# A change to a kernel

A Trainium2 kernel in raw Bass. Each change is traced through the code before it is run; then its result is given, and at the end why.

## The inputs

From the reference program:

~~~python
D_MODEL = 1024
BATCH = 1
SEQ = 128
DEPTH = 2
DEC_BATCH = 1
DEC_SEQ = 512
PAST_LEN = 128
GRID_W = 64
D_MIX = D_MODEL
D_ATTN = D_MIX // 2
D_CONV = D_MIX - D_ATTN
N_HEADS = 4
HEAD_DIM = D_ATTN // (2 * N_HEADS)
V_DIM = 2 * HEAD_DIM
CONV_W = 3
D_FF = 2816
ROPE_BASE = 10000.0
EPS = 1e-6
Q_BLOCK = 128
N_MOD = 6
D_IN = 3 * D_ATTN + 3 * D_CONV
SPLITS = (D_ATTN, 2 * D_ATTN, 3 * D_ATTN, 3 * D_ATTN + D_CONV, 3 * D_ATTN + 2 * D_CONV)
kernel_name = 'hybrid_diffattn_shortconv_dit_step'
_drawn_inputs = setup_inputs
def setup_inputs(seed: int = 0) -> dict:
    key = jax.random.key(seed)
    ks = jax.random.split(key, 24)
    f32 = jnp.float32
    nrm = lambda k, shape, s: jax.random.normal(k, shape, f32) * s
    return {
        'x_prompt': nrm(ks[0], (BATCH, SEQ, D_MODEL), 1.0),
        'x_sample': nrm(ks[1], (DEC_BATCH, DEC_SEQ, D_MODEL), 1.0),
        'cache_k': nrm(ks[2], (DEC_BATCH, DEPTH, PAST_LEN, N_HEADS, 2, HEAD_DIM), 1.0),
        'cache_v': nrm(ks[3], (DEC_BATCH, DEPTH, PAST_LEN, N_HEADS, V_DIM), 1.0),
        'c': nrm(ks[4], (DEC_BATCH, D_MODEL), 1.0),
        'c_ctx': nrm(ks[5], (D_MODEL,), 1.0),
        'w_mod': nrm(ks[6], (DEPTH, D_MODEL, N_MOD * D_MODEL), D_MODEL ** -0.5),
        'b_mod': nrm(ks[7], (DEPTH, N_MOD * D_MODEL), 0.02),
        'norm1_g': 1.0 + nrm(ks[8], (DEPTH, D_MODEL), 0.02),
        'w_in': nrm(ks[9], (DEPTH, D_MODEL, D_IN), D_MODEL ** -0.5),
        'q_norm_g': 1.0 + nrm(ks[10], (DEPTH, HEAD_DIM), 0.02),
        'k_norm_g': 1.0 + nrm(ks[11], (DEPTH, HEAD_DIM), 0.02),
        'lambda_q1': nrm(ks[12], (DEPTH, HEAD_DIM), 0.1),
        'lambda_k1': nrm(ks[13], (DEPTH, HEAD_DIM), 0.1),
        'lambda_q2': nrm(ks[14], (DEPTH, HEAD_DIM), 0.1),
        'lambda_k2': nrm(ks[15], (DEPTH, HEAD_DIM), 0.1),
        'subln_g': 1.0 + nrm(ks[16], (DEPTH, V_DIM), 0.02),
        'conv_w': nrm(ks[17], (DEPTH, CONV_W, D_CONV), CONV_W ** -0.5),
        'conv_norm_g': 1.0 + nrm(ks[18], (DEPTH, D_CONV), 0.02),
        'w_out': nrm(ks[19], (DEPTH, D_MIX, D_MODEL), D_MIX ** -0.5),
        'norm2_g': 1.0 + nrm(ks[20], (DEPTH, D_MODEL), 0.02),
        'w_up': nrm(ks[21], (DEPTH, D_MODEL, 2 * D_FF), D_MODEL ** -0.5),
        'ffn_conv_w': nrm(ks[22], (DEPTH, CONV_W, 2 * D_FF), CONV_W ** -0.5),
        'w_down': nrm(ks[23], (DEPTH, D_FF, D_MODEL), D_FF ** -0.5),
    }
def setup_inputs(seed=0):
    import zlib
    import numpy as np
    out = dict(_drawn_inputs(seed))
    spreads = {}
    factors = {'norm1_g': 2.932,
     'q_norm_g': 8.0,
     'lambda_q1': 3.171,
     'lambda_q2': 4.166,
     'lambda_k2': 5.615,
     'subln_g': 6.35,
     'conv_norm_g': 5.401,
     'norm2_g': 3.163}
    for name, (base, spread) in spreads.items():
        noise = np.random.default_rng([zlib.crc32(name.encode()), seed]).standard_normal(out[name].shape)
        drawn = base * np.exp(spread * noise) if base else spread * noise
        out[name] = __import__('jax').numpy.asarray(drawn.astype(out[name].dtype))
    for name, factor in factors.items():
        out[name] = (out[name] * factor).astype(out[name].dtype)
    return out
~~~

## The kernel

This version passes the check below. Parts that the changes do not touch are left out, as marked.

~~~python
import math
from contextlib import ExitStack
import concourse.bass as bass
import numpy as np
from concourse import mybir
F32 = mybir.dt.float32
F32R = mybir.dt.float32r
ALU = mybir.AluOpType
ACT = mybir.ActivationFunctionType
AX = mybir.AxisListType
ds = bass.ds
P = 128
D = 1024
KT = D // P
DEPTH = 2
SEQ, DEC, PAST = 128, 512, 128
NH, HD, VD = 4, 64, 128
D_ATTN = D_CONV = 512
# ... lines 19 to 24 left out
T = 644
HALF = T // 2
C_PROMPT, C_SAMPLE = 1, 130
TOK_TILES = [C_PROMPT] + [C_SAMPLE + P * i for i in range(DEC // P)]
NT = len(TOK_TILES)
# ... lines 30 to 32 left out
N_KEY = PAST + DEC
TILE_SEQ = [0] + [1] * (DEC // P)
K_PROMPT, K_PAST, K_SAMPLE = 0, SEQ, SEQ + PAST
UC = 256
SLOT = KT * UC
CHUNKS = [12, 10]
CH0 = [0, 12]
Q_U, C_U, O_U = 0, 6, 12
UP_U = [16, 36]
DN_U = [28, 46]
# ... lines 43 to 45 left out
MOD_LAYER = 24
# ... lines 47 to 49 left out
NORM1, MIXN, NORM2 = NT * KT, 2 * 4, 2 * KT
# ... lines 51 to 53 left out
def load_order():
    mod = [("mod", j) for j in range(MOD_LAYER)]
    split = [("split", n) for n in range(UP_U[0] + 2)]
    order = split[0:2] + mod[0:4] + split[2:4]
# ... lines 58 to 66 stand in the diff
def mod_raw(j):
    return ORDER.index(("mod", j))
V_BMOD, V_N1, V_N2, V_CONV, V_CNG, V_SUB, V_FFN = 0, 48, 56, 64, 76, 80, 128
V_ROWS0 = 81
V_FT = 2 * FF // P
V_N = V_FFN + 3 * V_FT
# ... lines 73 to 78 stand in the diff
                norm2_g, w_up, ffn_conv_w, w_down, ident_in, rope_in, y_prompt, y_sample, new_k, new_v):
    ctx = ExitStack()
    with ctx:
        def sb(name, shape, dt=F32, scope=None):
# ... lines 83 to 86 left out
        h_hi = sb("h_hi", [P, KT, T], F32R)
        h_lo = sb("h_lo", [P, KT, T], F32R)
        raw = sb("raw", [P, 2, SLOT])
        w_hi = sb("w_hi", [P, 2, SLOT], F32R)
        w_lo = sb("w_lo", [P, 2, SLOT], F32R)
        rb = sb("rb", [P, T])
        ssq = sb("ssq", [P, T])
        sq = sb("sq", [P, T])
        tmp = sb("tmp", [P, 2, T])
        ident = sb("ident", [P, P])
        ones = sb("ones", [P, P])
# ... lines 98 to 130 left out
        kc = sb("kc", [P, D_ATTN], scope=prep)
        prep.close()
        stage = ExitStack()
        xin = sb("xin", [P, NT, D], scope=stage)
# ... lines 135 to 143 left out
        g_hi = sb("g_hi", [P, CHUNKS[0] * T], F32R, scope=mlp)
        g_lo = sb("g_lo", [P, CHUNKS[0] * T], F32R, scope=mlp)
# ... lines 146 to 155 left out
        ps = ctx.enter_context(nc.psum_tensor("ps", [P, 8, 512], F32))
# ... lines 157 to 164 left out
        split_full = [sem("split_full0"), sem("split_full1")]
        unit_done = [sem("unit_done0"), sem("unit_done1")]
        mod_used = sem("mod_used")
        row_read, modT_full, mod_ready = sem("row_read"), sem("modT_full"), sem("mod_ready")
        c_in, small_in, ffn_in, x_in, kv_in, out_done = (
# ... lines 170 to 172 left out
        sq_added, y_out = sem("sq_added"), sem("y_out")
# ... lines 174 to 177 left out
        x_ready, sq_ready, ssq_ready = sem("x_ready"), sem("sq_ready"), sem("ssq_ready")
        stat_full, rms_ready = sem("stat_full"), sem("rms_ready")
        tmp_ready, hh_ready, h_ready = sem("tmp_ready"), sem("hh_ready"), sem("h_ready")
        qkv_full, qkv_read, qsq_ready, qsum_ready, qrms_ready, qk_ready, qkT_full, qkT_read, v_ready = (
# ... lines 182 to 188 left out
        orms_ready, on_ready, oT_full, oT_hi, oT_read, mix_ready = (
            sem(s) for s in ("orms_ready", "on_ready", "oT_full", "oT_hi", "oT_read", "mix_ready"))
        out_full = sem("out_full")
        up_read, taps_ready, silu_ready, gm_ready, gh_ready, g_ready = (
            sem(s) for s in ("up_read", "taps_ready", "silu_ready", "gm_ready", "gh_ready", "g_ready"))
        dn_read = sem("dn_read")
        yT_full, yT_read = sem("yT_full"), sem("yT_read")
# ... lines 196 to 198 left out
        def usable(l, n):
            return l * SPLIT_SLOT + n // 2 + 2
        def landed(l, r):
            return 32 * (RAW_PRE + 1) + l * (32 * RAW_SLOT) + 32 * (r // 2)
        def apart(eng):
            eng.sem_inc(spacer, 1)
# ... lines 205 to 210 left out
        def _(sp):
            def load(b, src, t0, tiles, cols, width):
                hf = tiles // 2
                dst = raw[:, b, 0:tiles * width].rearrange("p (t n) -> p t n", n=width)
# ... lines 215 to 221 left out
            with sp.Fori(0, DEPTH) as l:
# ... lines 223 to 236 left out
                def up_unit(b, j):
                    dst = raw[:, b, :].rearrange("p (s t n) -> p s t n", s=2, n=P)
# ... lines 239 to 262 left out
                with sp.Fori(0, CHUNKS[0] // 2 - 2) as i:
                    for b in range(2):
                        sp.wait_ge(split_full[b], l * SPLIT_SLOT + ((UP_U[0] + 2) // 2 + 2) + i)
                        up_unit(b, 2 * i + (4 + b))
                for c in range(2):
                    if c == 1:
                        with sp.Fori(0, CHUNKS[1] // 2) as i:
                            for b in range(2):
                                sp.wait_ge(split_full[b], l * SPLIT_SLOT + (UP_U[1] // 2 + 1) + i)
                                up_unit(b, 2 * i + (CH0[1] + b))
                    with sp.Fori(0, 4) as i:
# ... lines 274 to 284 stand in the diff
            cv = cache_v.rearrange("b l p h e -> p (b l) (h e)")
            nk = new_k.rearrange("b l p h s d -> p (b l) (h s d)")
            nv = new_v.rearrange("b l p h e -> p (b l) (h e)")
            with pool.Fori(0, DEPTH) as l:
                pool.wait_ge(stat_full, 3 * l + 1)
                pool.dma_start(kc[:, :], ck[:, ds(l, 1), :].rearrange("p a n -> p (a n)")).then_inc(kv_in, 16)
                pool.dma_start(v[:, 1, :], cv[:, ds(l, 1), :].rearrange("p a n -> p (a n)")).then_inc(kv_in, 16)
                pool.wait_ge(qk_ready, 2 * NT * l + NT + 1)
                apart(pool)
                pool.dma_start(nk[:, ds(l, 1), :].rearrange("p a n -> p (a n)"), qn[:, 0, :]).then_inc(nk_out, 16)
                pool.wait_ge(v_ready, NT * l + 1)
                apart(pool)
# ... lines 297 to 302 stand in the diff
            def gemm(out, b, kt, width, col, mov_hi, mov_lo, first=True, last=True):
                wh = w_hi[:, b, 0:kt * width].rearrange("p (t n) -> p t n", n=width)
                wl = w_lo[:, b, 0:kt * width].rearrange("p (t n) -> p t n", n=width)
                for k in range(kt):
                    mm(out, wh[:, k, col:col + P], mov_hi(k), start=first and k == 0, stop=False)
# ... lines 308 to 310 left out
            def mod_sum(l, h, u, b, landed_at):
                pe.wait_ge(raw_full[b], landed_at)
                if u == 0:
                    if l is not None:
                        pe.wait_ge(mod_ready, MOD_LAYER_G * l + h + MOD_PRE_G)
                    elif h:
                        pe.wait_ge(mod_ready, h)
                wu = raw[:, b, :].rearrange("p (t n) -> p t n", n=UC)
                for part in range(2):
                    for q in range(4):
                        k = 4 * part + q
                        ins = mm(ps[QUAD * q:QUAD * (q + 1), 7, u * UC:(u + 1) * UC], cT[:, k, :], wu[:, k, :],
                                 start=part == 0, stop=part == 1)
                ins.then_inc(mod_used, 1)
            def mod_turn(l, h):
                if l is None:
                    pe.wait_ge(row_read, h + 1)
                else:
                    pe.wait_ge(row_read, MOD_LAYER_G * l + h + (MOD_PRE_G + 1))
                    apart(pe)
                for t in range(4):
                    ins = mm(ps[:, 7, 2 * t:2 * t + 2], mod_row[:, t * P:(t + 1) * P], sel[:, :],
                             start=True, stop=True)
# ... lines 334 to 341 stand in the diff
            def pre_sum(h):
                for u in range(2):
                    mod_sum(None, h, u, u, 32 * (h + 1))
            def x_sample(ks):
                for k in ks:
# ... lines 347 to 355 left out
            nc.tensor.transpose(ps[:, 0, 0:P], crow[:, :], ident[:, :]).then_inc(setup_full, 1)
# ... lines 357 to 372 left out
            mm(ps[:, 4, :], ones[0:1, :], brow[0:1, 0:512], start=True, stop=True).then_inc(setup_full, 1)
            mm(ps[:, 5, 0:256], ones[0:1, :], brow[0:1, 512:768], start=True, stop=True).then_inc(setup_full, 1)
# ... lines 375 to 377 left out
            mod_turn(None, 1)
            x_sample(range(3, 5))
            pre_sum(2)
            x_sample(range(5, KT))
            mod_turn(None, 2)
            pre_sum(3)
            mod_turn(None, 3)
            with pe.Fori(0, DEPTH) as l:
                stat(l, 0)
                def qkv_unit(b, t, c0, signal, follow=False):
                    col = TOK_TILES[t]
                    wh = w_hi[:, b, :].rearrange("p (t n) -> p t n", n=UC)
                    wl = w_lo[:, b, :].rearrange("p (t n) -> p t n", n=UC)
                    out = ps[:, t, c0:c0 + UC]
                    for k in range(KT):
                        if follow:
                            pe.wait_ge(h_ready, (NORM1 + NORM2) * l + (t * KT + k + 1))
                        mm(out, h_hi[:, k, col:col + P], wh[:, k, :], start=k == 0, stop=False)
                        mm(out, h_hi[:, k, col:col + P], wl[:, k, :], start=False, stop=False)
                        ins = mm(out, h_lo[:, k, col:col + P], wh[:, k, :], start=False, stop=k == KT - 1)
                    if t == NT - 1:
# ... lines 399 to 409 stand in the diff
                        mod_turn(l, h - 1)
                    elif t % 2:
                        slot = b if u == 0 else 1 - b
# ... lines 413 to 418 stand in the diff
                        pe.wait_ge(split_full[1], usable(l, 1))
                    qkv_unit(b, t, b * UC, b == 1, follow=b == 0)
                    if (b, t) == (1, 0):
                        mod_sum(l, 0, 0, 0, landed(l, mod_raw(0)))
                    elif (b, t) == (1, 1):
                        mod_sum(l, 0, 1, 1, landed(l, mod_raw(1)))
                    elif (b, t) == (0, 2):
                        mod_turn(l, 0)
                    elif (b, t) == (0, 3):
                        mod_sum(l, 1, 0, 0, landed(l, mod_raw(2)))
                    elif (b, t) == (0, 4):
                        mod_sum(l, 1, 1, 1, landed(l, mod_raw(3)))
                with pe.Fori(1, 3) as p:
                    pe.wait_ge(split_full[0], l * SPLIT_SLOT + 2 + p)
                    for t in range(NT):
# ... lines 434 to 442 left out
                        ins.then_inc(qkT_full, 1)
                    pe.wait_ge(split_full[1], l * SPLIT_SLOT + 2 + p)
# ... lines 445 to 462 left out
                def qk_scores(i):
# ... lines 464 to 468 left out
                    for s in range(2):
                        if t == 0:
                            parts, k0 = [(0, SEQ)], K_PROMPT
                        else:
                            parts, k0 = ([(512, N_KEY), (0, 512)], [(384, N_KEY), (0, 384)])[s], K_PAST
# ... lines 474 to 515 left out
                for t in range(NT):
                    for hd in range(NH):
                        ins = nc.tensor.transpose(ps[:, 2 + t, hd * P:(hd + 1) * P], o[:, hd * NT + t, :],
                                                  ident[:, :])
# ... lines 520 to 561 stand in the diff
                        for s in range(2):
                            out = ps[:, 4 * b + 2 * s + h, 0:HALF]
# ... lines 564 to 582 stand in the diff
                pe.wait_ge(up_read, 22 * l + 2)
                up_half(1, 0)
                mod_turn(l, 11)
                pe.wait_ge(mod_ready, MOD_LAYER_G * l + (MOD_PRE_G + MOD_LAYER_G))
                apart(pe)
# ... lines 588 to 646 stand in the diff
            def rows(l, h):
                act.wait_ge(mod_used, 2 * h + 2 if l is None else MOD_LAYER * l + (MOD_PRE + 2 * h + 2))
                A(mod_row[:, :], ps[:, 7, :], ACT.Copy).then_inc(row_read, 1)
            act.wait_ge(const_ready, 1)
            act.dma_start(crow[0:KT, :], c_ctx.rearrange("(t n) -> t n", n=P)).then_inc(c_in, 16)
            act.dma_start(crow[KT:2 * KT, :], c_sample.rearrange("b (t n) -> (b t) n", n=P)).then_inc(c_in, 16)
            act.dma_start(ident[:, :], ident_in).then_inc(c_in, 16)
            act.dma_start(xin[:, 0, :], x_prompt[0]).then_inc(x_in, 16)
            act.dma_start(xin[:, 1:NT, :], x_sample[0].rearrange("(t p) n -> p t n", p=P)).then_inc(x_in, 16)
            act.wait_ge(c_in, 48)
            A(crow[:, :], crow[:, :], ACT.Silu).then_inc(silu_c, 1)
# ... lines 658 to 668 left out
            for dst, src in small:
                act.dma_start(dst, src).then_inc(small_in, 16)
# ... lines 671 to 674 left out
            rows(None, 0)
            act.wait_ge(lam_ready, 1)
            A(lam_s[:, :], lam_s[:, :], ACT.Exp).then_inc(lam_exp, 1)
            rows(None, 1)
            for k in range(KT):
# ... lines 680 to 686 stand in the diff
            with act.Fori(0, DEPTH) as l:
                def split_hi(n, i=None, size=SLOT):
                    b = n % 2
                    act.wait_ge(raw_full[b], at(landed(l, raw_of(n)), i, 32))
                    act.wait_ge(unit_done[b], at(l * SPLIT_SLOT + (n // 2 + 1), i))
                    A(w_hi[:, b, 0:size], raw[:, b, 0:size], ACT.Copy).then_inc(hi_done[b], 1)
                def rms(which, scale):
                    act.wait_ge(stat_full, 3 * l + (1 + which))
                    A(rb[:, :].rearrange("p (h n) -> p h n", h=2), ps[:, 0:2, 0:HALF], ACT.Sqrt,
                      bias=eps[:, :], scale=scale).then_inc(rms_ready, 1)
                def norm_hi(base, k, dst_src, vec):
                    act.wait_ge(tmp_ready, NORMED * l + (base + k + 1))
                    for dst, src, s in dst_src:
                        ins = A(dst, src, ACT.Identity, bias=modv[:, vec, k, s:s + 1])
                    ins.then_inc(hh_ready, 1)
                split_hi(0)
                rms(0, 1.0 / D)
                for t in range(NT):
# ... lines 705 to 714 stand in the diff
                        dst = kT[:, :, K_PAST:K_PAST + P]
                    elif n <= NT:
                        dst = qT[:, :, (n - 1) * P:n * P]
                    else:
                        t = n - 1 - NT
                        c0 = K_PROMPT if t == 0 else K_SAMPLE + (t - 1) * P
                        dst = kT[:, :, c0:c0 + P]
                    act.wait_ge(qkT_full, 11 * l + (n + 1))
                    A(dst, ps[:, bank, :].rearrange("p (s n) -> p s n", n=P), ACT.Copy).then_inc(qkT_read, 1)
# ... lines 724 to 752 left out
                for i in range(HALVES):
# ... lines 754 to 779 left out
                    if 2 <= i < ROUNDS + 2:
# ... lines 781 to 785 left out
                        if r == ROUNDS - 1:
                            act.drain()
# ... lines 788 to 796 left out
                for h in range(2):
                    for k in range(4):
                        act.wait_ge(tmp_ready, NORMED * l + (NORM1 + 4 * h + k + 1))
                        A(h_hi[:, 4 + k, h * HALF:(h + 1) * HALF], tmp_h[:, k, :], ACT.Copy).then_inc(hh_ready, 1)
                split_hi(C_U + 7)
                def square(k, i=None):
                    act.wait_ge(x_ready, at(16 * l + (KT + k + 1), i, 2))
                    kx = at(k % KT * T, i, 2 * T)
                    A(sq[:, :], xf[:, ds(kx, T)] if i is not None else xf[:, kx:kx + T], ACT.Square
                      ).then_inc(sq_ready, 1)
                for n in range(4):
# ... lines 808 to 822 stand in the diff
                    gate = CH0[c] + j
                    act.wait_ge(unit_done[b], at(done(l, n), i))
                    both = ps[:, 4 * b:4 * b + 4, 0:HALF]
                    A(ub[:, :, :].rearrange("p s (h n) -> p (s h) n", h=2), both, ACT.Copy)
# ... lines 827 to 832 left out
                    act.wait_ge(taps_ready, at(22 * l + (gate + 1), i, 2))
                    A(cen[:, 0, :], cen[:, 0, :], ACT.Silu).then_inc(silu_ready, 1)
                    act.wait_ge(gm_ready, at(22 * l + (gate + 1), i, 2))
                    A(g_hi[:, j * T:(j + 1) * T] if i is None else g_hi[:, ds(i * (2 * T) + j * T, T)],
                      gt[:, :], ACT.Copy).then_inc(gh_ready, 1)
                for c in range(2):
# ... lines 839 to 849 left out
                    for b in range(2):
                        if c:
                            square(KT + 6 + b)
                        else:
# ... lines 854 to 860 stand in the diff
            def mod_post(l, h):
                dve.wait_ge(modT_full, h + 1 if l is None else MOD_LAYER_G * l + (MOD_PRE_G + h + 1))
                if l is not None:
                    apart(dve)
                vec = h // 2 if l is None else (h // 2 + 2) % NMOD
                c0 = vec * KT + 4 * (h % 2)
                if l is None:
                    bias = vecs[:, 0, V_BMOD + c0:V_BMOD + c0 + 4]
                elif h < 8:
                    bias = vl[:, V_BMOD + c0:V_BMOD + c0 + 4]
                else:
                    bias = vecs[:, :, :].rearrange("p l n -> p (l n)")[
                        :, ds(((DEPTH - 1) - l) * V_N + (V_BMOD + c0), 4)]
                V.tensor_tensor(modv[:, vec, 4 * (h % 2):4 * (h % 2) + 4, :],
                                ps[:, 7, 0:8].rearrange("p (t s) -> p t s", s=2),
                                bias.unsqueeze(2).broadcast_to([P, 4, 2]), ALU.add).then_inc(mod_ready, 1)
            V.memset(crow[:, :], 0.0)
            dve.drain()
# ... lines 879 to 883 left out
            dve.drain()
# ... lines 885 to 913 left out
            dve.drain()
# ... lines 915 to 920 left out
            dve.drain()
# ... lines 922 to 925 left out
            dve.drain()
# ... lines 927 to 933 left out
                    V.tensor_copy(x[:, k, C_SAMPLE:C_SAMPLE + DEC], ps[:, (2 + k) % 5, :]).then_inc(xT_read, 1)
            def x_squares(ks):
                for k in ks:
# ... lines 937 to 950 stand in the diff
                    b = n % 2
                    dve.wait_ge(hi_done[b], at(l * SPLIT_SLOT + (n // 2 + 1), i))
                    V.tensor_tensor(w_lo[:, b, 0:size], raw[:, b, 0:size], w_hi[:, b, 0:size].bitcast(F32),
                                    ALU.subtract).then_inc(split_full[b], 1)
# ... lines 955 to 958 left out
                def norm_part(vec, base, c0, n, slots, segs):
                    V.reciprocal(rb[:, c0:c0 + n], rb[:, c0:c0 + n])
                    dve.drain()
                    count = slots.shape[1]
                    for i in range(KT + LAG):
                        if i < KT:
                            if i >= count:
                                dve.drain()
# ... lines 967 to 1039 left out
                for i in range(HALVES):
# ... lines 1041 to 1068 left out
                    if kind == 1:
                        dve.wait_ge(cg_read, 8 * l + (4 * pair + i % 4 + 1))
                        V.tensor_tensor(z[:, cols], ps[:, h, 0:HALF], z[:, cols], ALU.mult).then_inc(xb_read, 1)
                        if h:
# ... lines 1073 to 1075 left out
                            dve.drain()
                            V.tensor_scalar(tap[:, tile, :], z, cw(1), None, ALU.mult)
                            for j, off in ((0, 0), (2, 2)):
                                dve.drain()
# ... lines 1080 to 1082 left out
                            dve.drain()
                    elif kind == 2:
                        k = 2 * pair + tile
                        V.tensor_tensor(y[:, k, cols], ps[:, h, 0:HALF], tap[:, tile, cols], ALU.mult
                                        ).then_inc(xb_read, 1)
                        if h:
                            dve.drain()
# ... lines 1090 to 1100 stand in the diff
                        V.reduce_max(mx[:, i % 2, :],
                                     scores[:, 0:2 * N_KEY].rearrange("p (s n) -> p s n", s=2)[:, :, 0:w], AX.X)
                        dve.drain()
                        V.tensor_scalar(nbias[:, i % 2, :], mx[:, i % 2, :], -SCALE, None, ALU.mult
# ... lines 1105 to 1107 left out
                for t in range(NT):
                    c0 = TOK_TILES[t]
                    dve.wait_ge(oT_hi, NT * l + (t + 1))
                    V.scalar_tensor_tensor(out=h_lo[:, 0:4, c0:c0 + P],
# ... lines 1112 to 1114 left out
                                           op0=ALU.mult, op1=ALU.subtract).then_inc(oT_read, 1)
                dve.wait_ge(rms_ready, 3 * l + 2)
                for h in range(2):
                    V.reciprocal(rb[:, h * HALF:(h + 1) * HALF], rb[:, h * HALF:(h + 1) * HALF])
                    dve.drain()
                    for a, e in (((0, 1), (C_SAMPLE - 1, C_SAMPLE)) if h == 0 else ((T - 2, T),)):
                        V.memset(rb[:, a:e], 0.0)
                    dve.drain()
                    for i in range(4 + LAG):
# ... lines 1124 to 1128 left out
                        if i >= LAG:
                            k = i - LAG
                            dve.wait_ge(hh_ready, NORMED * l + (NORM1 + 4 * h + k + 1))
                            V.tensor_tensor(h_lo[:, 4 + k, h * HALF:(h + 1) * HALF], tmp_h[:, k, :],
                                            h_hi[:, 4 + k, h * HALF:(h + 1) * HALF].bitcast(F32), ALU.subtract
                                            ).then_inc(mix_ready, 1)
                split_lo(C_U + 7)
                def add_to_x(bank, vec, k, i, signal):
                    for c0, n, h, p0, s in PIECES:
                        g0 = (vec * KT + k) * 2 + s
                        gate = mf[:, g0:g0 + 1] if i is None else mf[:, ds(i * 4 + g0, 1)]
                        a = k * T + c0
                        xs = xf[:, a:a + n] if i is None else xf[:, ds(i * (2 * T) + a, n)]
                        ins = V.scalar_tensor_tensor(out=xs, in0=ps[:, bank + h, p0:p0 + n], scalar=gate, in1=xs,
                                                     op0=ALU.mult, op1=ALU.add)
                    ins.then_inc(signal, 1)
                def add_square(k, i, last):
                    dve.wait_ge(sq_ready, at(16 * l + (KT + k + 1), i, 2))
                    ins = V.tensor_tensor(ssq[:, :], ssq[:, :], sq[:, :], ALU.add)
                    if last:
                        ins.then_inc(ssq_ready, 1)
                    else:
                        dve.drain()
                V.memset(ssq[:, :], 0.0)
                for k in range(KT):
                    n = O_U + k // 2
                    if k % 2 == 0 and k:
                        mod_post(l, 5 + k // 2)
                    if k % 2:
                        dve.wait_ge(unit_done[n % 2], done(l, n))
# ... lines 1159 to 1166 stand in the diff
                dve.wait_ge(rms_ready, 3 * l + 3)
# ... lines 1168 to 1174 stand in the diff
                    dve.wait_ge(up_read, at(22 * l + (gate + 3), i, 2))
                    for tap_i, off in ((0, 0), (2, 2)):
                        for s in range(2):
                            w = V_FFN + tap_i * V_FT + s * (V_FT // 2) + gate
# ... lines 1179 to 1182 left out
                        if tap_i == 0:
                            dve.drain()
                    ins.then_inc(taps_ready, 1)
                    split_lo(n + 2, i, nxt_size)
                    dve.wait_ge(silu_ready, at(22 * l + (gate + 1), i, 2))
                    V.tensor_tensor(gt[:, :], cen[:, 0, :], cen[:, 1, :], ALU.mult).then_inc(gm_ready, 1)
                    dve.wait_ge(gh_ready, at(22 * l + (gate + 1), i, 2))
                    dst, hi = ((g_lo[:, j * T:(j + 1) * T], g_hi[:, j * T:(j + 1) * T]) if i is None else
                               (g_lo[:, ds(i * (2 * T) + j * T, T)], g_hi[:, ds(i * (2 * T) + j * T, T)]))
                    V.tensor_tensor(dst, gt[:, :], hi.bitcast(F32), ALU.subtract).then_inc(g_ready, 1)
                for c in range(2):
# ... lines 1194 to 1197 left out
                    for b in range(2):
                        up_post(c, b, None, 2 * (pairs - 1) + b, CHUNKS[c] * P)
                    if c:
                        V.memset(ssq[:, :], 0.0)
# ... lines 1202 to 1210 stand in the diff
                            split_lo(DN_U[c] + b + 2, i, CHUNKS[c] * P)
                    for b in range(2):
                        down_post(b, None, 6 + b)
                        if not c:
                            split_lo(DN_U[c] + 6 + b + 2)
def _tables():
    half = HD // 2
# ... lines 1218 to 1246 left out
~~~

## The check

Each version is built for the chip and then run in the instruction-level simulator with its race detector on. The run must end, and the outputs must be finite and agree with the reference within bounds. A version can fail by a data race, a semaphore race, a deadlock, NaN or inf, wrong values, a read of memory that it has not written, or a refusal by the build. The simulator fills memory that was never written with NaN and refuses most reads of bytes that still belong to an earlier tile. The race detector takes semaphore waits and drains, with what follows from them, as order. Queue order serves between TensorE's matmuls and transposes, except in the row-tile case below; on another engine it does not order a compute instruction's write after an earlier compute instruction's read, whatever the distance. It also counts as data races, when nothing orders them, two engines on one PSUM bank and 32-partition quadrant, reads included; two matmuls from different row tiles of one tiling mode into one bank and quadrant; and two Pool instructions in which different Q7 cores both read or both write the same 16 partitions, the cores being counted from each operand's start partition. A wait on an engine's compute instruction covers its earlier compute instructions. Most reads of SBUF or PSUM bytes last written under another tensor's name are refused, padding included.

## Change 1, to the kernel above

~~~diff
--- before.py
+++ after.py
@@ -58,9 +58,9 @@
     for h in range(2, 6):
         order += mod[2 * h:2 * h + 2] + split[h + 2:h + 3]
     order += split[8:14]
-    for h in range(6, 10):
+    for h in range(6, 9):
         order += mod[2 * h:2 * h + 2] + split[h + 8:h + 9]
-    return order + mod[20:24]
+    return order + mod[18:22] + split[17:18] + mod[22:24]
 ORDER = load_order()
 def raw_of(n):
     return ORDER.index(("split", n)) if n < UP_U[0] + 2 else n + MOD_LAYER
@@ -73,6 +73,8 @@
 ROUNDS = NH * NT
 HALVES = 24
 N_SMALL = 15
+YT_BANKS = [2, 3, 6, 7, 0, 1, 4, 5, 2, 3]
+YT_WAITS = {0: 4, 4: 7, NT: KT}
 LAM_INIT = [0.8 - 0.6 * math.exp(-0.3 * i) for i in range(DEPTH)]
 def hybrid_step(nc, x_prompt, x_sample, cache_k, cache_v, c_sample, c_ctx, w_mod, b_mod, norm1_g, w_in, q_norm_g,
                 k_norm_g, lambda_q1, lambda_k1, lambda_q2, lambda_k2, subln_g, conv_w, conv_norm_g, w_out,
@@ -274,11 +276,12 @@
                         for b in range(2):
                             sp.wait_ge(split_full[b], l * SPLIT_SLOT + (DN_U[c] // 2 + 1) + i)
                             load(b, w_down_v, l * (FF // P) + CH0[c], CHUNKS[c], (2 * i + b) * P, P)
-            for t in range(NT):
-                sp.wait_ge(yT_read, 2 * t + 2)
+            for j in range(2 * NT):
+                kh, t = divmod(j, NT)
+                sp.wait_ge(yT_read, j + 1)
                 dst = y_prompt[0] if t == 0 else y_sample[0, (t - 1) * P:t * P, :]
-                sp.dma_start(dst, xin[:, t, :]).then_inc(y_out, 16)
-            sp.wait_ge(y_out, 16 * NT)
+                sp.dma_start(dst[:, kh * 512:(kh + 1) * 512], xin[:, t, kh * 512:(kh + 1) * 512]).then_inc(y_out, 16)
+            sp.wait_ge(y_out, 16 * 2 * NT)
         @block.gpsimd
         def _(pool):
             ck = cache_k.rearrange("b l p h s d -> p (b l) (h s d)")
@@ -297,6 +300,8 @@
                 pool.dma_start(nv[:, ds(l, 1), :].rearrange("p a n -> p (a n)"), v[:, 0, :]).then_inc(out_done, 16)
             pool.wait_ge(out_done, 16 * DEPTH)
             pool.wait_ge(nk_out, 16 * DEPTH)
+        def at(expr, i, by=1):
+            return expr if i is None else expr + i * by
         @block.tensor
         def _(pe):
             mm = nc.tensor.matmul
@@ -334,8 +339,12 @@
                 ins.then_inc(modT_full, 1)
             def stat(l, which):
                 pe.wait_ge(ssq_ready, 3 * l + (1 + which))
-                for h in range(2):
-                    ins = mm(ps[:, h, 0:HALF], ones[:, :], ssq[:, h * HALF:(h + 1) * HALF], start=True, stop=True)
+                for last, part in enumerate((ssq, sq)):
+                    if last and which != 1:
+                        pe.wait_ge(sq_ready, 16 * l + KT * (1 + which // 2))
+                    for h in range(2):
+                        ins = mm(ps[:, h, 0:HALF], ones[:, :], part[:, h * HALF:(h + 1) * HALF],
+                                 start=not last, stop=bool(last))
                 ins.then_inc(stat_full, 1)
             pe.sem_inc(unit_done[0], 1)
             pe.sem_inc(unit_done[1], 1)
@@ -383,6 +392,10 @@
             pre_sum(3)
             mod_turn(None, 3)
             with pe.Fori(0, DEPTH) as l:
+                pe.wait_ge(kv_in, 32 * l + 32)
+                for s in range(4):
+                    ins = nc.tensor.transpose(ps[:, 5, s * P:(s + 1) * P], kc[:, s * P:(s + 1) * P], ident[:, :])
+                ins.then_inc(qkT_full, 1)
                 stat(l, 0)
                 def qkv_unit(b, t, c0, signal, follow=False):
                     col = TOK_TILES[t]
@@ -399,11 +412,6 @@
                         ins.then_inc(unit_done[b], 1)
                     elif signal:
                         ins.then_inc(qkv_full, 1)
-                pe.wait_ge(rms_ready, 3 * l + 1)
-                pe.wait_ge(kv_in, 32 * l + 32)
-                for s in range(4):
-                    ins = nc.tensor.transpose(ps[:, 5, s * P:(s + 1) * P], kc[:, s * P:(s + 1) * P], ident[:, :])
-                ins.then_inc(qkT_full, 1)
                 def pair_steps(h, b, t):
                     u = t // 2
                     if t == 0:
@@ -413,6 +421,7 @@
                         r2 = mod_raw(4 + 2 * b + u) // 2
                         mod_sum(l, h, u, slot,
                                 l * (32 * RAW_SLOT) + (h - b) * 48 + (32 * (RAW_PRE + 1 + r2) - 96))
+                pe.wait_ge(rms_ready, 3 * l + 1)
                 pe.wait_ge(split_full[0], usable(l, 0))
                 for b, t in ((0, 0), (1, 0), (0, 1), (1, 1), (0, 2), (0, 3), (0, 4), (1, 2), (1, 3), (1, 4)):
                     if (b, t) == (1, 0):
@@ -520,42 +529,58 @@
                     ins.then_inc(oT_full, 1)
                 stat(l, 1)
                 def out_unit(n, b):
-                    steps = [(0, 0), (1, 0), (0, 1), (1, 1)] if n == 0 else [(0, 0), (0, 1), (1, 0), (1, 1)]
-                    for i, (j, h) in enumerate(steps):
-                        if (i % 2 == 0) if n else h == 0:
+                    def chain(j, h, k0=0, k1=KT):
+                        wh, wl = (half[:, b, :].rearrange("p (t n) -> p t n", n=UC)[:, :, j * P:(j + 1) * P]
+                                  for half in (w_hi, w_lo))
+                        out = ps[:, 2 * j + h, 0:HALF]
+                        for k in range(k0, k1):
+                            if n == 0 and j == 0 and k >= 4:
+                                pe.wait_ge(mix_ready, MIXN * l + (4 * h + k - 3))
+                            hh, hl = (part[:, k, h * HALF:(h + 1) * HALF] for part in (h_hi, h_lo))
+                            mm(out, wh[:, k, :], hh, start=k == 0, stop=False)
+                            mm(out, wh[:, k, :], hl, start=False, stop=False)
+                            ins = mm(out, wl[:, k, :], hh, start=False, stop=k == KT - 1)
+                        if k1 == KT and h:
+                            ins.then_inc(unit_done[b] if j else out_full, 1)
+                    def pair_sum(u):
+                        r = mod_raw(2 * (n + 6) + u)
+                        mod_sum(l, n + 6, u, r % 2, landed(l, r))
+                    if n == 0:
+                        pe.wait_ge(x_ready, 16 * l + 8)
+                        pe.wait_ge(oT_read, NT * l + 3)
+                        chain(1, 0, 0, 4)
+                        pe.wait_ge(oT_read, NT * l + NT)
+                        chain(1, 1, 0, 4)
+                        pe.wait_ge(rms_ready, 3 * l + 2)
+                        apart(pe)
+                        chain(0, 0, 0, 4)
+                        chain(0, 1, 0, 4)
+                        for h in range(2):
+                            chain(0, h, 4)
+                            chain(1, h, 4)
+                        pair_sum(0)
+                        pair_sum(1)
+                    else:
+                        for j in range(2):
                             pe.wait_ge(x_ready, 16 * l + (2 * n + j + 7))
-                        wh = w_hi[:, b, :].rearrange("p (t n) -> p t n", n=UC)[:, :, j * P:(j + 1) * P]
-                        wl = w_lo[:, b, :].rearrange("p (t n) -> p t n", n=UC)[:, :, j * P:(j + 1) * P]
-                        out = ps[:, 2 * j + h, 0:HALF]
-                        for k in range(KT):
-                            if n == 0 and j == 0:
-                                if k == 0:
-                                    pe.wait_ge(oT_read, NT * l + (NT if h else 3))
-                                elif k >= 4:
-                                    pe.wait_ge(mix_ready, MIXN * l + (4 * h + k - 3))
-                            hh = h_hi[:, k, h * HALF:(h + 1) * HALF]
-                            mm(out, wh[:, k, :], hh, start=k == 0, stop=False)
-                            mm(out, wh[:, k, :], h_lo[:, k, h * HALF:(h + 1) * HALF], start=False, stop=False)
-                            ins = mm(out, wl[:, k, :], hh, start=False, stop=k == KT - 1)
-                        if i == 3:
-                            ins.then_inc(unit_done[b], 1)
-                        elif (j, h) == (0, 1):
-                            ins.then_inc(out_full, 1)
-                        if i == 0 and n:
-                            mod_turn(l, n + 5)
-                        elif i in (1, 2):
-                            mod_sum(l, n + 6, i - 1, (b + i - 1) % 2, landed(l, mod_raw(2 * n + 11 + i)))
-                pe.wait_ge(rms_ready, 3 * l + 2)
+                            chain(j, 0)
+                            if j == 0:
+                                mod_turn(l, n + 5)
+                            else:
+                                pair_sum(1)
+                            chain(j, 1)
+                            if j == 0:
+                                pair_sum(0)
                 pe.wait_ge(o_read, ROUNDS * l + ROUNDS)
                 for n in range(4):
                     pe.wait_ge(split_full[n % 2], usable(l, O_U + n))
                     out_unit(n, n % 2)
                 mod_turn(l, 9)
                 stat(l, 2)
-                def up_half(b, h, ks=(0, KT), follow=False):
+                def up_half(b, h, follow=False):
                     w = [[half[:, b, s * KT * P:(s + 1) * KT * P].rearrange("p (t n) -> p t n", n=P)
                           for s in range(2)] for half in (w_hi, w_lo)]
-                    for k in range(*ks):
+                    for k in range(KT):
                         if follow:
                             pe.wait_ge(h_ready, (NORM1 + NORM2) * l + (NORM1 + KT * h + k + 1))
                         hh, hl = (part[:, k, h * HALF:(h + 1) * HALF] for part in (h_hi, h_lo))
@@ -564,19 +589,19 @@
                             mm(out, w[0][s][:, k, :], hh, start=k == 0, stop=False)
                             mm(out, w[0][s][:, k, :], hl, start=False, stop=False)
                             ins = mm(out, w[1][s][:, k, :], hh, start=False, stop=k == KT - 1)
-                    if h and ks[1] == KT:
+                    if h:
                         ins.then_inc(unit_done[b], 1)
                 def up_pair_sum(h, u):
-                    mod_sum(l, h, u, u, landed(l, mod_raw(2 * h + u)))
+                    r = mod_raw(2 * h + u)
+                    mod_sum(l, h, u, r % 2, landed(l, r))
                 up_pair_sum(10, 0)
+                up_pair_sum(10, 1)
                 pe.wait_ge(split_full[0], usable(l, UP_U[0]))
                 pe.wait_ge(rms_ready, 3 * l + 3)
                 pe.wait_ge(up_read, 22 * l + 1)
                 up_half(0, 0, follow=True)
-                up_pair_sum(10, 1)
-                up_half(0, 1, (0, 4), follow=True)
                 mod_turn(l, 10)
-                up_half(0, 1, (4, KT), follow=True)
+                up_half(0, 1, follow=True)
                 for u in range(2):
                     up_pair_sum(11, u)
                 pe.wait_ge(split_full[1], usable(l, UP_U[0] + 1))
@@ -588,59 +613,63 @@
                 up_half(1, 1)
                 for c in range(2):
                     if c:
-                        pe.wait_ge(dn_read, 8 * l + (2 + 8))
+                        pe.wait_ge(dn_read, 8 * l + (2 + 7))
                     apart(pe)
                     with pe.Fori(1 - c, CHUNKS[c] // 2) as i:
                         for b in range(2):
                             pe.wait_ge(split_full[b], l * SPLIT_SLOT + (UP_U[c] // 2 + 2) + i)
                             pe.wait_ge(up_read, 22 * l + 2 * i + (CH0[c] + b + 1))
+                            if c and b:
+                                pe.wait_ge(dn_read, 8 * l + (2 + 8))
+                                apart(pe)
                             for h in range(2):
                                 up_half(b, h)
-                    def down(b, k0, k1):
+                    def down(b, h, k0, k1):
                         kf = CHUNKS[c]
                         wh, wl = (half[:, b, 0:kf * P].rearrange("p (t n) -> p t n", n=P) for half in (w_hi, w_lo))
-                        for h in range(2):
-                            out = ps[:, 2 * b + h, 0:HALF]
-                            for k in range(k0, k1):
-                                gh, gl = (g[:, k * T + h * HALF:k * T + (h + 1) * HALF] for g in (g_hi, g_lo))
-                                mm(out, wh[:, k, :], gh, start=k == 0, stop=False)
-                                mm(out, wh[:, k, :], gl, start=False, stop=False)
-                                ins = mm(out, wl[:, k, :], gh, start=False, stop=k == kf - 1)
-                        if k1 == kf:
+                        out = ps[:, 4 * b + h, 0:HALF]
+                        for k in range(k0, k1):
+                            gh, gl = (g[:, k * T + h * HALF:k * T + (h + 1) * HALF] for g in (g_hi, g_lo))
+                            mm(out, wh[:, k, :], gh, start=k == 0, stop=False)
+                            mm(out, wh[:, k, :], gl, start=False, stop=False)
+                            ins = mm(out, wl[:, k, :], gh, start=False, stop=k == kf - 1)
+                        if h and k1 == kf:
                             ins.then_inc(unit_done[b], 1)
-                    for part in range(2):
-                        pe.wait_ge(g_ready, 22 * l + (CH0[c] + CHUNKS[c] - (0 if part else 2)))
-                        apart(pe)
-                        for b in range(2):
-                            if part == 0:
-                                pe.wait_ge(split_full[b], usable(l, DN_U[c] + b))
-                                if c == 0:
-                                    pe.wait_ge(dn_read, 8 * l + (b + 1))
-                                else:
-                                    pe.wait_ge(x_ready, 16 * l + (b + 15))
-                                down(b, 0, CHUNKS[c] - 2)
-                            else:
-                                down(b, CHUNKS[c] - 2, CHUNKS[c])
+                    def bank_read(b, i):
+                        if c == 0:
+                            pe.wait_ge(dn_read, at(8 * l + (b + 1), i, 2))
+                        else:
+                            pe.wait_ge(x_ready, at(16 * l + (b + 15), i, 2))
+                    last = CHUNKS[c] - 2
+                    pe.wait_ge(g_ready, 22 * l + (CH0[c] + last))
+                    for b in range(2):
+                        pe.wait_ge(split_full[b], usable(l, DN_U[c] + b))
+                        bank_read(b, None)
+                        down(b, 0, 0, last)
+                        if b == 0:
+                            down(b, 1, 0, last)
+                    pe.wait_ge(g_ready, 22 * l + (CH0[c] + CHUNKS[c]))
+                    apart(pe)
+                    down(0, 0, last, CHUNKS[c])
+                    down(0, 1, last, CHUNKS[c])
+                    down(1, 0, last, CHUNKS[c])
+                    down(1, 1, 0, CHUNKS[c])
                     with pe.Fori(1, 4) as i:
                         for b in range(2):
                             pe.wait_ge(split_full[b], l * SPLIT_SLOT + (DN_U[c] // 2 + 2) + i)
-                            if c == 0:
-                                pe.wait_ge(dn_read, 8 * l + 2 * i + (b + 1))
-                            else:
-                                pe.wait_ge(x_ready, 16 * l + 2 * i + (b + 15))
-                            down(b, 0, CHUNKS[c])
-            pe.wait_ge(ssq_ready, 3 * DEPTH + 1)
+                            bank_read(b, i)
+                            for h in range(2):
+                                down(b, h, 0, CHUNKS[c])
             for j in range(2 * NT):
-                t, kh = j // 2, j % 2
+                kh, t = divmod(j, NT)
+                if j in YT_WAITS:
+                    pe.wait_ge(x_ready, 16 * DEPTH + YT_WAITS[j])
                 if j >= 8:
                     pe.wait_ge(yT_read, j - 7)
                 for s in range(4):
-                    k = 4 * kh + s
-                    ins = nc.tensor.transpose(ps[:, j % 8, s * P:(s + 1) * P],
-                                              x[:, k, TOK_TILES[t]:TOK_TILES[t] + P], ident[:, :])
+                    ins = nc.tensor.transpose(ps[:, YT_BANKS[j], s * P:(s + 1) * P],
+                                              x[:, 4 * kh + s, TOK_TILES[t]:TOK_TILES[t] + P], ident[:, :])
                 ins.then_inc(yT_full, 1)
-        def at(expr, i, by=1):
-            return expr if i is None else expr + i * by
         @block.scalar
         def _(act):
             A = nc.scalar.activation
@@ -680,7 +709,9 @@
                 if k == 3:
                     rows(None, 2)
                 act.wait_ge(xT_read, k + 3)
-                if k:
+                if k == KT - 1:
+                    act.wait_ge(ssq_ready, 1)
+                elif k:
                     act.wait_ge(sq_added, k)
                 A(sq[:, :], x[:, k, :], ACT.Square).then_inc(sq_ready, 1)
             rows(None, 3)
@@ -705,10 +736,10 @@
                     for k in range(KT):
                         norm_hi(t * KT, k, [(h_hi[:, k, TOK_TILES[t]:TOK_TILES[t] + P], tmp_t[:, k, :],
                                              TILE_SEQ[t])], 0)
+                        if t == 3 and k == 3:
+                            rows(l, 0)
                     if t == 0:
                         split_hi(1)
-                    if t == 3:
-                        rows(l, 0)
                 def qk_copy(n):
                     bank = 5 if n == 0 else 5 + (n - 1) % NT % 2
                     if n == 0:
@@ -808,15 +839,16 @@
                     square(2 * n)
                     rows(l, 6 + n)
                     square(2 * n + 1)
-                    split_hi(O_U + n + 2)
+                    if n < 3:
+                        split_hi(O_U + n + 2)
+                rows(l, 10)
                 rms(2, 1.0 / D)
                 for h in range(2):
                     for k in range(KT):
                         norm_hi(NORM1 + MIXN + KT * h, k,
                                 [(h_hi[:, k, c0:c0 + n], tmp_h[:, k % 4, p0:p0 + n], s)
                                  for c0, n, hf, p0, s in PIECES if hf == h], 3)
-                        if h and k == 3:
-                            rows(l, 10)
+                split_hi(UP_U[0] + 1)
                 rows(l, 11)
                 def up_post(c, b, i, j, nxt_size):
                     n = UP_U[c] + j
@@ -854,7 +886,8 @@
                             split_hi(DN_U[c] + 6 + b + 2)
             for j in range(2 * NT):
                 act.wait_ge(yT_full, j + 1)
-                A(xin[:, j // 2, (j % 2) * 512:(j % 2) * 512 + 512], ps[:, j % 8, :], ACT.Copy).then_inc(yT_read, 1)
+                kh, t = divmod(j, NT)
+                A(xin[:, t, kh * 512:(kh + 1) * 512], ps[:, YT_BANKS[j], :], ACT.Copy).then_inc(yT_read, 1)
         @block.vector
         def _(dve):
             V = nc.vector
@@ -937,14 +970,14 @@
                     dve.wait_ge(sq_ready, k + 1)
                     dve.drain()
                     V.tensor_tensor(ssq[:, :], ssq[:, :], sq[:, :], ALU.add).then_inc(
-                        ssq_ready if k == KT - 1 else sq_added, 1)
+                        ssq_ready if k == KT - 2 else sq_added, 1)
             x_copies(range(0, 3))
             mod_post(None, 1)
             x_copies(range(3, 5))
             x_squares(range(0, 3))
             x_copies(range(5, KT))
             mod_post(None, 2)
-            x_squares(range(3, KT))
+            x_squares(range(3, KT - 1))
             mod_post(None, 3)
             with dve.Fori(0, DEPTH) as l:
                 def split_lo(n, i=None, size=SLOT):
@@ -1090,11 +1123,13 @@
                             if k == 0:
                                 V.tensor_tensor(ssq[:, :], y[:, k, :], y[:, k, :], ALU.mult)
                             else:
-                                V.tensor_tensor(sq[:, :], y[:, k, :], y[:, k, :], ALU.mult)
-                                dve.drain()
-                                ins = V.tensor_tensor(ssq[:, :], ssq[:, :], sq[:, :], ALU.add)
+                                ins = V.tensor_tensor(sq[:, :], y[:, k, :], y[:, k, :], ALU.mult)
                                 if k == 3:
                                     ins.then_inc(ssq_ready, 1)
+                                dve.drain()
+                                if k < 3:
+                                    V.tensor_tensor(ssq[:, :], ssq[:, :], sq[:, :], ALU.add)
+                                    dve.drain()
                     if i < ROUNDS:
                         w = P if i % NT == 0 else N_KEY
                         dve.wait_ge(qk_full, ROUNDS * l + (i + 1))
@@ -1159,8 +1194,9 @@
                     else:
                         dve.wait_ge(out_full, 4 * l + (k // 2 + 1))
                     add_to_x(2 * (k % 2), 2, k, None, x_ready)
-                    add_square(k, None, k == KT - 1)
-                    if k % 2:
+                    if k < KT - 1:
+                        add_square(k, None, k == KT - 2)
+                    if k % 2 and k < KT - 1:
                         split_lo(n + 2)
                 mod_post(l, 9)
                 gains(3, V_N2)
@@ -1168,7 +1204,9 @@
                 for h in range(2):
                     norm_part(3, NORM1 + MIXN + KT * h, h * HALF, HALF, tmp_h,
                               [(c0, n, p0, s) for c0, n, hf, p0, s in PIECES if hf == h])
-                mod_post(l, 10)
+                    if h == 0:
+                        mod_post(l, 10)
+                split_lo(UP_U[0] + 1)
                 mod_post(l, 11)
                 def up_post(c, b, i, j, nxt_size):
                     n, gate = UP_U[c] + j, CH0[c] + j
@@ -1202,9 +1240,9 @@
                         dve.drain()
                     def down_post(b, i, j):
                         dve.wait_ge(unit_done[b], at(done(l, DN_U[c] + j), i))
-                        add_to_x(2 * b, 5, j, i, x_ready if c else dn_read)
-                        if c:
-                            add_square(KT + j, i, j == KT - 1)
+                        add_to_x(4 * b, 5, j, i, x_ready if c else dn_read)
+                        if c and j < KT - 1:
+                            add_square(KT + j, i, j == KT - 2)
                     with dve.Fori(0, 3) as i:
                         for b in range(2):
                             down_post(b, i, b)
~~~

### Trace

1. The hunks in order.
 - Load order: raw slots for mod 18..23 and split 17 are swapped.
 - New tables `YT_BANKS` and `YT_WAITS`.
 - sp: output goes out as ten half-row DMAs gated on `yT_read`.
 - `at` moves above the tensor block.
 - `stat` sums `ssq` and `sq` in PSUM banks 0 and 1.
 - The kc transposes into bank 5 move before `stat(l, 0)`.
 - `out_unit` is rewritten (banks 0-3), and `up_half` and `up_pair_sum` are reordered.
 - `down` uses banks 4b+h; final transposes use `YT_BANKS`.
 - act: `sq` gate at k=7, `rows(l,0)` and `rows(l,10)` moved, `split_hi(UP_U[0]+1)` moved.
 - dve: `ssq_ready` fires one square earlier, the kind-2 square is changed, `mod_post(l,10)` and `split_lo(UP_U[0]+1)` moved, and `add_to_x(4 * b, ...)`.

2. Load order. Before, the h=6..9 loop gave mod 12..19 with splits 14..17, then mod 20..23. Now it gives mod 12,13,s14, 14,15,s15, 16,17,s16, then mod 18,19,20,21, s17, mod 22,23. The list still has 24 mods and 18 splits, 42 entries. The preceding entries: 4 splits and 4 mods, then h=2..5 give 8 mods and 4 splits (splits 4..7), then splits 8..13. That is index 0..25, so mod12 = 26, 13 = 27, s14 = 28, mod14 = 29, 15 = 30, s15 = 31, 16 = 32, 17 = 33, s16 = 34, mod18 = 35, 19 = 36, 20 = 37, 21 = 38, s17 = 39, 22 = 40, 23 = 41. Raw parity must match b = n%2 for splits: s14 at 28 even, s15 at 31 odd, s16 at 34 even, s17 at 39 odd. It holds. Mod 20 sits at odd 37, which is why `up_pair_sum` now takes `r % 2`; mod 22 at 40 is slot 0. `pair_sum` also takes `r % 2`: n=3 has h=9, mods 18 (slot 1) and 19 (slot 0). The sp loader that consumes ORDER is left out; its waits are presumably derived from ORDER, and its printed fragment shows none of them.

3. Are the mods consumed in an order the loads can follow? Slot 0 sequence: mod12(26), s14(28), mod15(30), mod16(32), s16(34), mod19(36), mod21(38), mod22(40). Slot 1: mod13(27), mod14(29), s15(31), mod17(33), mod18(35), mod20(37), s17(39), mod23(41).
 Consumption on PE: n=0 pair_sum(6): 12 (26), 13 (27). n=1: 14 (29) then 15 (30), called as `pair_sum(0)` after j=0 and `pair_sum(1)` in j=1: 14 then 15. n=2: 16, 17. n=3: 18, 19. Then 20, 21, 22, 23. All mods are in load order. Splits on act: s14 after square(0), rows, square(1) at n=0; s15 at n=1; s16 at n=2. s17 after the NORM2 norm, so unit 39 is freed late, and mod 23 (41) waits for it. In PE, mod 23 is summed after `up_half(0,1)`, before `split_full[1]`. s17 needs the norms (hh_ready), not mod 23. Closed.

4. s17 gate: `unit_done[1]` for unit 15 on PE is in out_unit(3), finished before. `split_full[1]` at `usable(l, 17)`. `split_lo(17)` in dve is after the norm_part pair and before `mod_post(l, 11)`. Does the norm need anything after s17? `mod_turn(l,10)` comes after `up_half(0,0)`. `up_half(0,0,follow)` needs h_ready 0..7 for h=0. dve: norm_part(h=0) then mod_post(10) then norm_part(h=1). mod_post(10) waits modT_full from `mod_turn(l,10)`, which PE issues after `up_half(0,0)`, which needs only h=0 norms. `mod_turn(10)` waits row_read of `rows(l,10)`, on act before `rms(2)`, and that waits mod_used for mods 20, 21.

5. Does `rows(l,10)` before `rms(2)` deadlock? PE: after out_unit(3), mod_turn(9), stat(l,2), then both up_pair_sum(10) calls. stat(l,2) waits `sq_ready` 16l+16 and ssq_ready; both come from act squares before rows(10) and from dve. mod 20 (slot 1, 37) follows mod 18 (35) freed by PE in n=3. mod 21 (38) follows mod 19 (36). Both load freely. mod_used fires, and act goes on. `rows` reads bank 7 while PE stat wrote banks 0,1: disjoint. mod_turn(9) reads bank-7 output by dve `mod_post(l,9)`; then up_pair_sum(10,0) waits `mod_ready` at MOD_LAYER_G*l+10+MOD_PRE_G in u==0. dve does mod_post(9) after the k loop. No cycle.

6. Is `mod_post` at k even in dve matched with PE? Loop k=0..7: k=2: mod_post(6), k=4: mod_post(7), k=6: mod_post(8). PE: out_unit(1): chain(0,0), mod_turn(6), chain(0,1). mod_turn(6) needs rows(6) on act: at n=0 act order is square(0), rows(6), square(1), split_hi(14). rows(6) waits mod_used for mods 12, 13, which PE issues after all n=0 chains. dve k=0 waits out_full from chain(0,1) n=0; k=1 waits unit_done. Good. square(1) needs x_ready from dve k=1; add_square(1) dve waits sq_ready; then split_lo(14) waits act. s14 (28) sits behind mod13 on load order; mod13 is slot 1 (27). Slot 0's previous is 26 = mod12, consumed by PE. Closed. n=1: out_unit(1) waits x_ready 16l+9 (n=1,j=0: 2+7=9), so k=0 added, and dve after k=1 runs split_lo, then mod_post(6). PE's chain(0,1) of n=1 sits after mod_turn(6): no reverse wait. pair_sum(0) for h=7 (u=0) waits mod_ready for mod_post(6), which dve runs at k=2 before waiting out_full. Good.

7. Banks in out_unit: banks 2j+h; bank 0,1 for j=0 are shared with the statistic. n=0: chain(1,*) into banks 2,3 starts before `rms_ready`. Who last read banks 2 and 3? The oT transposes write `ps[:, 2 + t, hd * P...]`: banks 2..6, read by act (oT_hi) then dve (oT_read). oT_read 3 covers t=0..2, banks 2,3,4; chain(1,1) into bank 3 waits all. chain(1,0) reads h_hi/h_lo k 0..3 columns 0..321: tiles t=0 (1..128), t=1 (130..257), t=2 (258..385). Three tiles cover it; pad columns 0 and 129 are not written by these lines, as before the change. chain(1,1) covers 322..643. chain(0,0) writes bank 0 after rms_ready 3l+2, so act read the stat.

8. Are the chain splits safe? chain(1,0,0,4) opens bank 2 with start, chain(0,0) bank 0: separate banks, one group each. The resumed chains have `start=k == 0` false. chain(1,h,4) has no mix_ready wait, but chain(0,h,4) for the same h precedes it. The increments: k1==KT and h: chain(0,1) gives out_full, chain(1,1) gives unit_done. dve k=0 `out_full` covers both halves. dve reads banks 0,1 while PE goes on in bank 3: disjoint. The `x_ready` 16l+8 wait is the previous values. For l=0 it must be reachable: who increments x_ready before layer 0's adds? Count: PE n=1 used 16l+9 for k=0 added, so base is 16l+8 with 8 from setup and c=1 downs adding 8 to the layer. The setup line is unseen, but the old code waited 2n+j+7 = 7 and 8 at n=0... the old n=0 wait was on h==0 steps with j=0,1, hence 8 was waited before too. Reachable.

9. Stat. Part 0: ssq with start, no stop; part 1: sq, start false, stop. For h=0,1 these are two groups in different banks, 0 and 1. `sq` for which=0, l=0: act's k=7 square waits ssq_ready 1 (after dve has added k=6, so the previous sq was read), then increments sq_ready to 8; PE waits 16*0+8*(1+0)=8. For l=1 which=0: 16+8=24: sq_ready counts 8 setup + 16 for layer 0 = 24. For which=2: 16l+16. These match add_square's 16l+KT+k+1 at k=7 = 16l+16.
 For which=1, sq is written by dve, and ssq_ready comes on that instruction; a wait on it covers earlier dve instructions, such as the ssq add, followed by drain. `V.tensor_tensor(sq...)` k=1: the ssq add then drains; k=2's sq rewrite follows that drain. k=3's sq write after drain. Good; the k=0 ssq write: drain after? `dve.drain()` after the if/else at the k>0 branch only; k=0's ssq to k=1's add lies many drains apart.

10. Who overwrites `sq` after stat? which=0, l: next in the lines shown, dve sq write at k=1 in kind 2, far after; dve waited for rms_ready earlier in the layer. Is PE's read complete? out_full increments on a later PE instruction. which=2: next write of sq by act square(KT+6) peeled and Fori in c=1, gated on x_ready from down; fine. ssq memset for c=1 by dve: after rms_ready 3l+3. And ssq at `V.memset(ssq)` before out: after dve waited rms_ready 3l+2, ordered.
 Does act's square(k) WAR against dve's add_square for the former k? square(k) waits x_ready for k, incremented by add_to_x(k) after add_square(k-1) on dve; a wait covers earlier dve instructions. For k=7, add_square(6) precedes add_to_x(7). Ordered. Setup k=7 likewise: act waits ssq_ready 1, the k=6 add.
 Setup ssq_ready count: one per stat, 3l+1. Layer: which=1 one, which=2 at k=6, c=1 one at j=6. j=6 is in the peeled calls `down_post(b, None, 6 + b)`; good. The earlier `pe.wait_ge(ssq_ready, 3*DEPTH+1)` becomes x_ready waits.

11. sq after the last layer: act squares 14, 15 run and nothing reads the last; harmless. Could x_ready rise unread? The final waits are 16*2+4 at j=0, +7 at j=4, +8 at j=5.

12. Final count: x_ready final = 8 + 16*2 = 40 = 32+8. After k=3: 32+4=36. j=0..3 have kh=0, k 0..3, t 0..3 need x k<4 complete. Banks 2,3,6,7 for j=0..3: down uses banks 0,1 (b=0) and 4,5 (b=1). Banks 2,3,6,7 free; bank 6,7 last read in up_post by act before g_ready; bank 7 by mod_post, before. Up_half banks 4b+2s+h: banks 0..7; up_read gates. j=4 (kh=0,t=4) bank 0: waits 7, so x_ready of k=6 is done, whose banks 4*(6%2)=0,1 have been read. j=5 waits 8, bank 1; j=6,7 banks 4,5 after k=7 read. j=8 waits yT_read 1 for bank 2 (j=0) and j=9 yT_read 2 for bank 3. Right. PE has issued all down units earlier. dve reads x in add while PE reads: reads of other k. OK.

13. down banks: c=0. Old banks 2b+h, now 4b+h. `bank_read(b,None)` waits dn_read 8l+(b+1) for c==0: dn_read base: old same. Is 1 reachable at l=0? dn_read gives 8 per layer from c=0 plus, by (2+8), 2 extra at the start or per... 8l+2+8 complete after layer's c=0; so base is 2 with 8l+b+1 meaning nothing pending for the layer's first units. Then who guards banks 0,1,4,5 at the first down of c=0 against up_post reads? The last up units: j=10 (b=0) banks 0..3, j=11 (b=1) banks 4..7. down(0,0) after g_ready 22l+(CH0+CHUNKS-2) = 10 gates only, that is gates 0..9. Banks 0,1 hold gate 10's data! Act copies `both` banks 4b..4b+3 (dve's taps wait up_read at gate+3).

14. That is tested: before, down(0) used banks 0,1 and down(1) banks 2,3 at the same point, both banks of gate 10, with no printed up_read wait. So gate 10's banks must be drained by some other line: `usable(l, DN_U[c]+0)`, i.e. split_full[0] for unit 28. In dve's up_post, `split_lo(n + 2, ...)` for n=26 gives unit 28, and comes after `dve.wait_ge(up_read, ...)` and the taps, so act's reads for gate 10 precede it. `up_read` is signalled in unseen dve or act lines, and dve waits at gate+3, base 2. So dve's split_lo of 28 follows up_read of gate 10. Unit 29 follows gate 11's, hence split_full[1] at usable(29) covers banks 4..7. down(1,0) into bank 4 waits `split_full[1], usable(l, 29)`. Correct: that closes it, and c=1 likewise with 46, 47.

15. down interleaving: down(0,0,0,10), down(0,1,..), down(1,0,0,10), then g_ready full, remaining k, then down(1,1,0,12) in full. start only at k=0, `stop` at the last. Banks 0,1,4,5. unit_done for b=0 after h=1's end; for b=1 after down(1,1). dve j=0 reads banks 0,1 at unit_done[0] while PE writes 4,5. Good.
 Then i loop: bank_read(b,i): c=0: 8l+b+1+2i; base 2 means 2+8l+2i-2+b+1: unit 2i+b-2 done. Right. c==1: 16l+15+b+2i: base 16l+16 at c=1 start, first b=0, i=0: 15, last c=0? satisfied; i=1: 17+b = unit b done. Right.

16. c=1 up: needs banks 0..7. PE waits dn_read 8l+2+7: units 0..6 done, thus banks 0,1 read; banks 4,5 of unit 7 (b=1) may still be read. b=0 up writes banks 0..3: free. b=1 waits +8 before writing 4..7. Banks 2,3,6,7: up_read gates those. Good, this bank map fits. g buffers: c=1 g_hi writes gate through act after taps of unit; act's writes of g_hi[0] versus PE's last down c=0 reads: act waits for unit_done of up unit, later in PE queue. Closed.

17. kc transposes in bank 5 before stat(l,0): kv_in 32l+32 depends on pool `stat_full, 3*l+1`, from stat(l,0). The line `pool.wait_ge(stat_full, 3 * l + 1)` precedes both loads that give kv_in, and PE's wait on kv_in now precedes stat(l,0), which alone raises stat_full to 3l+1. For l=0: PE waits kv_in 32, which the printed pool lines alone raise to 32; pool waits stat_full 1, which PE raises only after. Could another line raise either? The pool loop runs from l=0 with no load ahead of it in the lines shown; kv_in at 32(l+1) counts exactly these two DMAs per layer. stat_full is incremented only in `stat`; waits at 3l+1+which from act match three per layer with base zero. So the cycle is real unless left-out lines prime either semaphore. The omitted pool lines sit after the l-loop's `qk_ready` part; the region between `pool.wait_ge(stat_full...)` and the loads is fully printed and the diff does not change it.

18. Could the priming hide in omitted lines? If stat_full had a base of 1, act's `rms(0)` wait of 3l+1 would pass before the statistic, a race in the passing version. If kv_in were primed by 32, the passing wait 32l+32 would not cover the kc load. Neither fits a passing kernel.

19. Weighing. Banks, counts and load order hold. The first fault met, on every schedule, is at layer 0: PE sits at `pe.wait_ge(kv_in, 32 * l + 32)` while pool sits at `pool.wait_ge(stat_full, 3 * l + 1)`. Each waits on the other, so the forecast is a deadlock before any output is written.

Verdict before the run: it deadlocks (chance of passing: 3 in 100).

### Result

The version deadlocked.

~~~text
DeadlockException: Deadlock detected!
simulate(): machine quiescent with 15 timeline(s) still parked — deadlock:
  Core 0: PL waits for PE, PE waits for PL.
  The program has branches, so an instruction said to be still to come may never run.
  Core 0: PL is stuck at I-8209 (FusedRegOps, just before kernel.py:293): stat_full (Sem134) is 0 and must be >= 1. PE I-1120 (Matmult, kernel.py:346) would add 1, but comes 9 instructions after I-1103, where PE is stuck; 2 more instructions would add to it.
  Core 0: PE is stuck at I-1103 (Matmult, kernel.py:397): kv_in (Sem116) is 0 and must be >= 32. PL I-912 (DMACopy, kernel.py:293) would add 16, but comes 1 instruction after I-8209, where PL is stuck; 1 more instruction would add to it.
  Core 0: SP is stuck at I-134 (EventSemaphore, just before kernel.py:218): split_full1
~~~

## Trying a fix

Step 17 found this: PL is stuck before line 293 on stat_full 0 of 1; PE is stuck at line 397 on kv_in 0 of 32. The block moved ahead of `stat(l, 0)` closes the cycle; placing it directly behind keeps pool's gate and the early transposes.

~~~diff
--- before.py
+++ after.py
@@ -393,9 +393,9 @@
             mod_turn(None, 3)
             with pe.Fori(0, DEPTH) as l:
+                stat(l, 0)
                 pe.wait_ge(kv_in, 32 * l + 32)
                 for s in range(4):
                     ins = nc.tensor.transpose(ps[:, 5, s * P:(s + 1) * P], kc[:, s * P:(s + 1) * P], ident[:, :])
                 ins.then_inc(qkT_full, 1)
-                stat(l, 0)
                 def qkv_unit(b, t, c0, signal, follow=False):
                     col = TOK_TILES[t]
~~~

`stat(l, 0)` now raises stat_full before PE waits for kv_in, so pool can load. Bank 5 now also receives down results, but `sq_ready` in `stat` follows act's wait on the last `x_ready`, hence the vector reads of that bank. All counts stay as they were. The remaining risk is a second fault in the load order, the new down banks or left-out lines, which the early deadlock would have hidden. Chance of passing: 80 in 100.

The patched version passed the check.

The run confirms that the cycle between PE and Pool is gone and that the load order, bank map and counts which it hid hold in the simulator; the patched version was not run on a chip. The patch cures the fault with no added wait. It gives up only the transposes' place ahead of `stat(l, 0)`; they still precede PE's wait on `rms_ready`.

## Why change 1 failed

A wait holds back what follows it on its queue, so two waits that each precede the other's increment never end. Before the change, the `kc` transposes stood behind `stat(l, 0)`, whose last matmul lets Pool load.

A chip would hang too; the Trainium skill's page on debugging hangs lists an unsatisfiable set of semaphore waits as a cause.

The trace in hindsight. Step 17 decided it, and step 18 rightly argued that neither semaphore could have been primed.

Some details are false. Step 1 has the raw slots of mods 18 to 23 swapped with split 17, but only mods 20 and 21 and split 17 change places. Step 5 has `mod_turn(9)` read bank 7, which it writes and `mod_post(l, 9)` reads. Step 17 speaks of omitted Pool lines, but the Pool block is printed whole, between the listing and the diff.

None of these bears on the verdict.

Step 2's loader, step 8's starting count of `x_ready` and step 14's `up_read` signals rested on left-out lines; the patched version's pass bears those out in the simulator, since the patch leaves them alone.

To carry over. When a wait is moved earlier on one engine's queue, find the instruction that raises its semaphore and check that no wait ahead of that instruction needs, directly or through another engine, something the first engine issues only after the moved wait.
